# A change to a kernel

A Trainium2 kernel in raw Bass. Each change is traced through the code before it is run; then its result is given, and at the end why.

## The inputs

From the reference program:

~~~python
D_MODEL = 1024
BATCH = 1
SEQ = 512
DEPTH = 2
GRID_W = 64
CTX_LEN = 256
HEAD_DIM = 64
MIX_HALF = D_MODEL // 2
N_MOD = 9
D_FF = ((8 * D_MODEL // 3 + 127) // 128) * 128
EPS = 1e-6
ROPE_THETA = 10000.0
NEG = -1e30
N_EVEN = (DEPTH + 1) // 2
N_ODD = DEPTH // 2
A_HEADS = MIX_HALF // HEAD_DIM
A_KV_HEADS = A_HEADS // 4
WINDOW = 128
A_BLOCK = 128
A_W = A_HEADS * HEAD_DIM
A_KV = A_KV_HEADS * HEAD_DIM
B_GROUPS = MIX_HALF // HEAD_DIM
B_CHUNK = 128
B_W = B_GROUPS * HEAD_DIM
EVEN_SPLIT = [A_W, A_W + A_KV, A_W + 2 * A_KV, A_W + 2 * A_KV + B_W]
EVEN_IN = A_W + 2 * A_KV + 2 * B_W
EVEN_MIX = A_W + B_W
POOL_WINDOWS = (2, 4, 8, 16)
C_GROUPS = len(POOL_WINDOWS)
C_W = MIX_HALF
C_GROUP_W = C_W // C_GROUPS
D_HEADS = MIX_HALF // HEAD_DIM
D_W = D_HEADS * HEAD_DIM
NA_ROWS = 8
NA_COLS = 16
ODD_SPLIT = [C_W, C_W + D_W, C_W + 2 * D_W]
ODD_IN = C_W + 3 * D_W
ODD_MIX = C_W + D_W
DEPTH_2 = 1
HEAD_DIM_2 = 128
DN_HEADS = D_MODEL // 256
CONV_WIDTH = 4
CHUNK = 64
def setup_inputs(seed=0):
    out = dict(first_inputs(seed))
    for name, value in second_inputs(seed + 1).items():
        if name != "x":
            out[name + "_2"] = value
    return out
def setup_inputs(seed=0):
    import zlib
    import numpy as np
    out = dict(_drawn_inputs(seed))
    spreads = {}
    factors = {'ctx': 2.836,
     'a_q_gain': 8.0,
     'a_k_gain': 8.0,
     'a_sink': 8.0,
     'b_v_gain': 7.67,
     'b_bias': 3.44,
     'c_scale': 2.851,
     'd_q_gain': 8.0,
     'd_k_gain': 8.0,
     'd_rpb': 8.0,
     'norm_w_2': 5.685,
     'dn_dt_bias_2': 8.0,
     'dn_norm_w_2': 8.0,
     'q_norm_w_2': 8.0,
     'k_norm_w_2': 8.0}
    for name, (base, spread) in spreads.items():
        noise = np.random.default_rng([zlib.crc32(name.encode()), seed]).standard_normal(out[name].shape)
        drawn = base * np.exp(spread * noise) if base else spread * noise
        out[name] = jnp.asarray(drawn.astype(out[name].dtype))
    for name, factor in factors.items():
        out[name] = (out[name] * factor).astype(out[name].dtype)
    return out
~~~

## The kernel

This version passes the check below. Parts that the changes do not touch are left out, as marked.

~~~python
import concourse.bass as bass
from concourse import mybir
import math
import numpy as np
from contextlib import ExitStack
P = 128
D = 1024
KD = D // P
TX, TC = 512, 256
T = TX + TC
TZ = T + 2
ZROW = T + 64
# ... lines 13 to 18 left out
FORMED = (1, 2)
# ... lines 20 to 25 left out
UNITS = 7
# ... lines 27 to 55 left out
        self.n, self.stage, self.k = n, stage, k
# ... lines 57 to 64 left out
        self.first = k == 0 and stage.name.endswith("up0")
        self.made = (3, 4, 2) if k == 1 and stage.name.endswith("up0") else (0, 1, 2)
        self.order = (0, 1, 2, 3, 4, 6, 5) if self.first else tuple(range(UNITS))
def plan():
    stages = []
    for f in range(4):
        for i, (_, pairs) in enumerate(PARTS[f]):
            up = (pairs, KD, "formed") if f in FORMED else (2 * pairs, KD, "full+" if f < 3 else "x")
            stages += [Stage(f"ffn{f}_up{i}", *up),
                       Stage(f"ffn{f}_down{i}", KD, pairs, "full" if f < 3 else "own_x")]
        if f == 0:
            stages += [Stage("ev_qkv", 7, KD, "full+"), Stage("ev_uv", 8, KD, "full+"),
                       Stage("ev_out", 8, KD, "full")]
# ... lines 78 to 88 left out
def stream(stages):
# ... lines 90 to 96 left out
    def mods_beside(s, k):
# ... lines 98 to 101 left out
        formed = s.name[:4] in [f"ffn{f}" for f in FORMED]
# ... lines 103 to 115 left out
def build(nc, t):
    f32, f32r = mybir.dt.float32, mybir.dt.float32r
    ALU, ACT, AX = mybir.AluOpType, mybir.ActivationFunctionType, mybir.AxisListType
    STAGES = plan()
    ST = {s.name: s for s in STAGES}
    TILES, ADA, MODS = stream(STAGES)
    PROD, NTILES = TILES[ADA_START:], len(TILES)
    ctx = ExitStack()
    with ctx:
# ... lines 125 to 314 left out
        f_made, snapped, f_read, f_gate, f_silu = [S(x) for x in
            ("weight_forms_made", "products_copied", "products_read", "gates_scaled", "gates_silu")]
        n_sd, NORM_OF_FFN = S("norm_sd"), [0, 2, 3, 5]
        def done(n, step=None):
            tile = TILES[n]
            return tile.p + (tile.steps if step is None else tile.order.index(step) + 1)
        DR, SILU, last_in, slot, banks = {}, {}, {}, 1, {}
        DUOS = []
        READS, COPIES = [0], [0]
        for tile in PROD:
            if isinstance(tile, Pair):
                s = tile.s = len(DUOS)
                DUOS.append(tile)
# ... lines 328 to 359 left out
            if tile.stage.name == "od_out" and tile.k in (2, 3, 4):
                slot, first_slot = (2, slot) if tile.k == 2 else (3, first_slot) if tile.k == 3 else (1 - slot, None)
                if tile.k == 4:
                    slot = TILES[tile.n - 4].slot
# ... lines 364 to 389 left out
        class Load:
# ... lines 391 to 395 left out
            def raw(self, a=0, b=None):
                at = self.at % WMAX
                return raw[:, self.at // WMAX, at + a:at + (self.words if b is None else b)]
            def lo(self, a=0, b=None):
                at = self.at % WMAX
                return rawl[:, self.at // WMAX, at + a:at + (self.words if b is None else b)]
        def down_of_formed(stage):
            return stage.name[:4] in [f"ffn{f}" for f in FORMED] and "_down" in stage.name
# ... lines 404 to 430 left out
        SPLITS, OWN, SUMS_AT = {}, {}, {}
        for tile, a, b in zip(PROD, PROD[1:] + [None], PROD[2:] + [None, None]):
# ... lines 433 to 438 left out
            if tile.stage is ST["ffn2_down5"] and b.stage is ST["od_in_x"]:
                SPLITS[n] = [(b.n, 0), (b.n + 1, 0)] if b.k == 0 else []
            before = TILES[tile.stage.n[-1] + 1] if tile.stage.n[-1] + 1 < NTILES else None
            if isinstance(before, Pair):
                sums, units = ((6, {6: (0, 1), 7: (2, 3)}) if tile.stage is ST["ev_out"] else
                               (1, {1: (0, 1), 2: (2, 3)}) if before.first else (2, {4: (0, 1), 6: (2, 3)}))
                SPLITS[n] += [(before.n, i) for i in units.get(tile.k, ())]
                if tile.k == sums:
                    SUMS_AT[n] = before.s
# ... lines 448 to 450 left out
        for tile in PROD:
            if isinstance(tile, Pair):
                OWN[tile.n] = [4, 5, 6] if TILES[tile.n - 1].stage is not tile.stage else []
# ... lines 454 to 471 left out
        for n, beside in MODS.items():
            tile = TILES[n]
# ... lines 474 to 481 left out
        def acc(n, a, b):
            at = TILES[n].slot * TILES[n].stage.pitch + TILES[n].stage.origin
# ... lines 484 to 491 left out
        def load_tile(sp, n, src):
            tile = TILES[n]
# ... lines 494 to 521 left out
            eng.wait_ge(raw_loaded[load.half], load.landed)
        def unit_raw(n, i):
            tile = TILES[n]
            if i in (1, 2, 3):
                return made_w[:, tile.made[i - 1], :]
            load = tile.up if i in (4, 6) else tile.gate
            return load.raw(0, UNIT) if i in (0, 4) else load.raw(UNIT, WMAX)
        def unit_lo(n, i):
            tile = TILES[n]
            if i in (1, 2, 3):
                return made_l[:, tile.made[i - 1], :]
            load = tile.up if i in (4, 6) else tile.gate
            return load.lo(0, UNIT) if i in (0, 4) else load.lo(UNIT, WMAX)
        def hi_of(n, i=0):
            tile = TILES[n]
            count = UNIT if isinstance(tile, Pair) else tile.words
            return wh[:, HI_AT[n, i]:HI_AT[n, i] + count]
        def lo_of(n, i=0):
            return unit_lo(n, i) if isinstance(TILES[n], Pair) else TILES[n].load.lo()
        def split_hi(act, n, i=0):
            tile = TILES[n]
            if isinstance(tile, Pair):
                if i in (0, 5, 6):
                    landed(act, tile.up if i == 6 else tile.gate)
                else:
                    act.wait_ge(f_made, 4 * tile.s + {1: 1, 4: 2, 2: 3, 3: 4}[i])
                x = unit_raw(n, i)
            else:
                landed(act, tile.load)
                x = tile.load.raw()
            if HI_WAIT[n, i]:
                act.wait_ge(tile_done, HI_WAIT[n, i])
            nc.scalar.activation(hi_of(n, i), x, ACT.Copy).then_inc(w_hi, 1)
        def split_lo(dve, n, i=0):
            tile = TILES[n]
            dve.wait_ge(w_hi, SPLIT_NO[n, i])
            if isinstance(tile, Pair):
                dve.wait_ge(f_made, 4 * tile.s + (3 if i < 2 else 4))
                x = unit_raw(n, i)
            else:
                x = tile.load.raw()
            nc.vector.tensor_tensor(lo_of(n, i), x, hi_of(n, i), ALU.subtract).then_inc(w_lo, 1)
        def hi_beside(act, n):
            for m, i in SPLITS[n]:
                split_hi(act, m, i)
# ... lines 567 to 573 stand in the diff
                split_lo(dve, m, i)
        def chunk_products(stage, n, q, xh, xl):
            at = TILES[n].slot * stage.pitch
            hi, lo = hi_of(n), lo_of(n)
            segs = ((0, TC, TC), (TC, TX + 2, 512)) if TILES[n].unnormed else stage.segs
            for j, (w, x) in enumerate(((hi, xh), (hi, xl), (lo, xh))):
                for s, e, to in segs:
                    last = nc.tensor.matmul(
                        psum[:, at + to:at + to + e - s],
                        w[:, q * P:(q + 1) * P], x[:, q, s:e],
                        start=(q == 0 and j == 0), stop=(q == stage.chunks - 1 and j == 2))
            return last
        def weights_ready(pe, n):
            pe.wait_ge(w_lo, SPLIT_NO[n, 0])
            if TILES[n].free:
                pe.wait_ge(*TILES[n].free)
        def products(pe, stage, xh, xl, ready=None, side=None, then=None, own_ready=None, freed=None, first=0, early=None, end=None):
            if ready:
                first = 2
                pair = stage.n[0:2]
                for q in range(stage.chunks):
                    ready(q)
                    for n in pair:
                        if q == 0:
                            weights_ready(pe, n)
                        last = chunk_products(stage, n, q, xh, early if early is not None and q < NEARLY else xl)
                        if q == stage.chunks - 1:
                            last.then_inc(tile_done, 1)
                    if side:
                        side(q)
            own = first
            for k in range(first, end or stage.tiles):
                n = stage.n[k]
                weights_ready(pe, n)
                for q in range(stage.chunks):
                    if own_ready and k == own:
                        own_ready(q)
                    last = chunk_products(stage, n, q, xh, xl)
                    if freed and k == stage.tiles - 1 and q < stage.chunks - 1:
                        last.then_inc(freed, 1)
                last.then_inc(tile_done, 1)
                if then:
                    then(k)
        def act_tiles(act, stage, use=None):
            for k, n in enumerate(stage.n):
# ... lines 619 to 625 left out
        def drain_row(dve, stage, n, dst, lead=0):
# ... lines 627 to 637 left out
        def drain_to(dve, stage, dst, lead=0, norm=None, then=None):
            def use(n, k):
                if norm is not None and k == 0:
# ... lines 641 to 645 left out
        def residual(dve, stage, gate, n, k):
            dve.wait_ge(tile_done, done(n))
            for g, s, e, a in stage.parts:
                x, col = acc(n, a, a + e - s), gate(k, g)
                if col is None:
# ... lines 651 to 655 left out
        def drain_residual(dve, stage, gate, norm=None, split=None):
            def use(n, k):
                residual(dve, stage, gate, n, k)
                if k >= 1:
# ... lines 660 to 663 left out
                    if norm is not None:
# ... lines 665 to 674 left out
            if norm is not None:
# ... lines 676 to 753 left out
        def operand_lo(dve, k, c, scale, shifts=None):
            if (c % 4 == 0 if shifts is None else shifts) and k in NORM_SHIFT:
# ... lines 756 to 771 left out
            raw_form, scale = forms(c // 2)[0], norm_scale(k)
            first, second = (EVEN, ODD)[c % 2]
            act.wait_ge(mod_done, MOD_OF_NORM[k])
            nc.scalar.activation(raw_form[:, second, 0:HF], h[:, c, P:TX], ACT.Copy, scale=scale(c, 0))
            nc.scalar.activation(raw_form[:, first, TC:HF], h[:, c, 0:P], ACT.Copy, scale=scale(c, 0))
            nc.scalar.activation(raw_form[:, first, 0:TC], h[:, c, TX:T], ACT.Copy, scale=scale(c, 1)).then_inc(z_in, 1)
        def z_shifts(pool, k, c):
            layer, kind = NORM_SHIFT[k]
            raw_form = forms(c // 2)[0]
            first, second = (EVEN, ODD)[c % 2]
            nc.gpsimd.tensor_copy(raw_form[:, first, HF:FW], mod[:, layer, kind, c, :])
            nc.gpsimd.tensor_copy(raw_form[:, second, HF:FW], mod[:, layer, kind, c, :]).then_inc(z_shift, 1)
        def z_first(dve, k, m):
            x = forms(m)[0]
            dve.wait_ge(z_in, KD * FORM_NORMS[k] + 2 * m + 1)
            dve.wait_ge(z_shift, KD * FORM_NORMS[k] + 2 * m + 1)
            nc.vector.tensor_tensor(x[:, 6], x[:, 5], x[:, UNITS + 1], ALU.subtract).then_inc(z_made, 1)
        def z_sums(dve, k, m):
            x, base = forms(m)[0], 16 * FORM_NORMS[k]
            dve.wait_ge(z_in, KD * FORM_NORMS[k] + 2 * m + 2)
            dve.wait_ge(z_shift, KD * FORM_NORMS[k] + 2 * m + 2)
            nc.vector.tensor_tensor(x[:, 4], x[:, 3], x[:, UNITS + 1], ALU.subtract).then_inc(z_made, 1)
            dve.wait_ge(z_made, base + made_at(k, m, 1))
            nc.vector.scalar_tensor_tensor(x[:, 2], x[:, 6], -1.0, x[:, 3], ALU.mult, ALU.subtract).then_inc(z_made, 1)
            dve.wait_ge(z_made, base + made_at(k, m, 3))
            nc.vector.scalar_tensor_tensor(x[:, 1], x[:, 2], -1.0, x[:, 0], ALU.mult, ALU.subtract).then_inc(z_made, 1)
        def made_at(k, m, i):
            return 4 * m + i
        def z_hi(act, k, m):
            x, z = forms(m)
            act.wait_ge(z_made, 16 * FORM_NORMS[k] + made_at(k, m, 4))
            nc.scalar.activation(z[:, UNITS:2 * UNITS], x[:, 0:UNITS], ACT.Copy).then_inc(n_hi, 1)
        def z_lo(dve, k, m):
            x, z = forms(m)
            dve.wait_ge(z_made, 16 * FORM_NORMS[k] + made_at(k, m, 4))
            dve.wait_ge(n_hi, forms_at(k, m))
            nc.vector.tensor_tensor(z[:, 0:UNITS], x[:, 0:UNITS], z[:, UNITS:2 * UNITS], ALU.subtract).then_inc(n_z, 1)
        def z_group_hi(act, k, g):
            x, z = forms(3)
            a, b = GROUPS[g]
            act.wait_ge(z_made, 16 * FORM_NORMS[k] + made_at(k, 3, (1, 3, 4)[g]))
            nc.scalar.activation(z[:, UNITS + a:UNITS + b], x[:, a:b], ACT.Copy).then_inc(n_hi, 1)
        def z_group_lo(dve, k, g):
            x, z = forms(3)
            a, b = GROUPS[g]
# ... lines 817 to 823 stand in the diff
            f5, f6, f3 = [made_w[:, room, :] for room in pair.made]
            to, x, y, step, made = ((f5, u1, u2, 1, 0), (u1, u1, g1, None, 1), (f6, f5, g1, 2, 1), (f3, f6, g2, 3, 3))[i]
            before = [x.n for x in DUOS[:s] if step and x.made[step - 1] == pair.made[step - 1]]
            landed(dve, pair.up if i == 0 else pair.gate)
            if made:
# ... lines 829 to 835 stand in the diff
                operand_hi(act, k, c)
                square(act, k, c, stage.tokens)
            return use
        def squares_of(act, k, stage):
            def use(n, c):
                act.wait_ge(drained, DR[n])
                square(act, k, c, stage.tokens)
            return use
        def norm_sums(pe, k):
            if k == 0:
                pe.wait_ge(x_sq, 6)
                for a in range(T // P):
                    to = NPS[k] + zcol(a).start
                    last = nc.tensor.matmul(psum[:, to:to + P], ssx[:, a:a + 1].to_broadcast([P, P]), ident[:],
                                            start=True, stop=True)
                last.then_inc(n_sum, 1)
                return
            pe.wait_ge(n_add, KD * k)
            for g, s, e, a in norm_parts(k):
                for i in range(s, e, 256):
                    to = NPS[k] + a + i - s
                    last = nc.tensor.matmul(psum[:, to:to + 256], ones[:], scr[:, SQ_ALL, i:i + 256],
                                            start=True, stop=True)
            last.then_inc(n_sum, 1)
        def norm_first(k):
            return TC if NORM_TOKENS[k] == TX else 0
        def norm_logs(act, k):
            act.wait_ge(n_sum, k + 1)
            at = norm_first(k)
            nc.scalar.activation(rf[:, at:T], psum[:, NPS[k] + at:NPS[k] + T], ACT.Ln,
                                 bias=eps_c[:, 0:1], scale=1.0 / D).then_inc(n_sd, 1)
        def norm_roots(act, k):
            at = norm_first(k)
            act.wait_ge(n_sd, k + 1)
            nc.scalar.activation(rf[:, at:T], rf[:, at:T], ACT.Exp, scale=-0.5).then_inc(n_r, 1)
        def norm_factors(dve, k):
            dve.wait_ge(n_r, k + 1)
        SUMS_BEHIND = {0: 3, 1: 2, 2: 3, 3: 2, 4: 3, 5: 1, 6: 3}
        def beside_first(pe, k):
            return dict(ready=lambda q: pe.wait_ge(n_z, OPERAND_SPLITS[k] + q + 1),
                        side=lambda q: beside(pe, k, q))
        def beside(pe, k, q):
            if k == 0 and q == 0:
                ada_columns(pe, 2)
# ... lines 880 to 933 left out
        def ffn_parts(f):
            return [(ST[f"ffn{f}_up{i}"], ST[f"ffn{f}_down{i}"], f * NJ + at) for i, (at, _) in enumerate(PARTS[f])]
        def ffn_pe(pe, f):
            k = NORM_OF_FFN[f]
            for up, down, pairs in ffn_parts(f):
                if f in FORMED:
# ... lines 940 to 951 left out
        def formed_products(pe, up, norm):
            def step_of(n, step, ms):
                pair = TILES[n]
# ... lines 955 to 972 left out
            for n in up.n:
                if not TILES[n].first:
# ... lines 975 to 981 left out
                pe.wait_ge(*TILES[n].sums_free)
# ... lines 983 to 986 left out
        def formed_act(act, f, up, pairs):
            for k, n in enumerate(up.n):
                pair = TILES[n]
                s, jj = pair.s, pairs + k
                second = s and DUOS[s - 1].first
# ... lines 992 to 996 left out
                def copy(to, step, read, read_first, at=0):
                    other, last = DUOS[s + at], DUOS[s + at - 1] if s + at else None
# ... lines 999 to 1004 left out
                    norm_logs(act, NORM_OF_FFN[f])
                else:
                    for i in OWN[n]:
                        split_hi(act, n, i)
                if not second:
                    copy(s_a, 0, 3, 1)
                if pair.first:
                    norm_roots(act, NORM_OF_FFN[f])
                if not pair.first and not second:
                    copy(s_b, 1, 2, 4)
                paired = len(units) == UNITS
                if paired:
                    split(1)
                if not pair.first:
                    copy(s_u, 2, 1, 5)
                if paired:
                    split(2)
                act.wait_ge(f_gate, now + 1)
                nc.scalar.activation(fgate[:, 1, 0:HF], fgate[:, 1, 0:HF], ACT.Silu,
                                     bias=fgate[:, 1, HF:HF + 1]).then_inc(f_silu, 1)
                split(3)
                if pair.first:
                    copy(s_a, 0, 3, 1, 1)
                act.wait_ge(f_gate, now + 2)
                nc.scalar.activation(fgate[:, 0, 0:TC], fgate[:, 0, 0:TC], ACT.Silu, bias=fgate[:, 0, HF + 1:FW])
                nc.scalar.activation(fgate[:, 0, TC:HF], fgate[:, 0, TC:HF], ACT.Silu,
                                     bias=fgate[:, 0, HF:HF + 1]).then_inc(silu_done, 1)
                act.wait_ge(f_gate, now + 3)
                nc.scalar.activation(fhidh[:, k, HF:T], fup[:, 1, 0:HF], ACT.Copy).then_inc(f_silu, 1)
                split(1)
                if pair.first:
                    copy(s_b, 1, 2, 4, 1)
                act.wait_ge(f_read, READS[s + 1])
                nc.scalar.activation(fhidh[:, k, 0:HF], fup[:, 0, 0:HF], ACT.Copy).then_inc(hid_hi, 1)
                if f == FORMED[0] and k == 1 and pairs == f * NJ:
                    c_rows_act(act, 1)
        def formed_dve(dve, f, up, pairs):
            late = []
            for k, n in enumerate(up.n):
                pair = TILES[n]
                s, jj = pair.s, pairs + k
                bank = lambda step: psum[:, pair.banks[step] * 512:pair.banks[step] * 512 + FW]
                gate, val, r = fgate, fup, (rf[:, 0:HF], rf[:, HF:T])
                before = DUOS[s - 1] if s else pair
                paired = isinstance(TILES[n + 1], Pair)
# ... lines 1050 to 1056 stand in the diff
                    dve.wait_ge(tile_done, done(n, step))
                def add(to, a, b, count):
                    nc.vector.tensor_tensor(to, a, b, ALU.add).then_inc(f_read, 1)
                    dve.wait_ge(f_read, read0 + count)
                def hidden_lo(k, jj, half):
                    at = slice(half * HF, half * HF + HF)
                    if half:
                        dve.wait_ge(f_silu, 2 * s + 2)
                    else:
                        dve.wait_ge(hid_hi, jj + 1)
                    ins = nc.vector.tensor_tensor(fhidl[:, k, at], val[:, half, 0:HF], fhidh[:, k, at], ALU.subtract)
                    if not half:
                        ins.then_inc(hid_done, 1)
                if pair.first:
                    made(0, 1, 2)
                    norm_factors(dve, NORM_OF_FFN[f])
                    ready(2)
                    dve.wait_ge(snapped, COPIES[s] + 1)
                    add(s_u[:], s_a[:], bank(2), 1)
                    add(s_b[:], s_u[:], bank(1), 2)
                    split_lo(dve, *later[0])
                    ready(3)
                    add(gate[:, 1], s_b[:], bank(3), 3)
                else:
                    own = [4, 5, 6] if OWN[n] or before.first else [2, 3, 4, 5, 6]
                    for i in own[:2]:
                        split_lo(dve, n, i)
                    for k0, jj0 in late:
                        hidden_lo(k0, jj0, 0)
                    for i in own[2:]:
                        split_lo(dve, n, i)
                    made(0, 1, 2)
                    ready(3)
                    dve.wait_ge(snapped, COPIES[s] + 3)
                    add(gate[:, 1], bank(3), s_u[:], 1)
                nc.vector.tensor_tensor(gate[:, 1, 0:HF], gate[:, 1, 0:HF], r[1], ALU.mult).then_inc(f_gate, 1)
                made(3)
                if not pair.first:
                    split_lo(dve, *later[0])
                ready(4)
                if pair.first:
                    add(val[:, 1], bank(4), s_b[:], 4)
                    add(val[:, 0], bank(4), s_u[:], 5)
                else:
                    add(val[:, 1], bank(4), s_b[:], 2)
                link(dve, "dve", nc.vector.scalar_tensor_tensor(val[:, 1, 0:HF], val[:, 1, 0:HF], -1.0, r[1],
                                                                ALU.mult, ALU.mult))
                split_lo(dve, *later[1])
                ready(5)
                if pair.first:
                    nc.vector.tensor_copy(gate[:, 0, HF:FW], bank(5)[:, HF:FW])
                    nc.vector.tensor_tensor(gate[:, 0, 0:HF], bank(5)[:, 0:HF], r[0], ALU.mult).then_inc(f_gate, 1)
                    for i in (2, 3):
                        split_lo(dve, n + 1, i)
                else:
                    add(gate[:, 0], bank(5), s_a[:], 3)
                    nc.vector.tensor_tensor(gate[:, 0, 0:HF], gate[:, 0, 0:HF], r[0], ALU.mult).then_inc(f_gate, 1)
                dve.wait_ge(f_silu, 2 * s + 1)
                nc.vector.scalar_tensor_tensor(val[:, 1, 0:HF], val[:, 1, 0:HF], val[:, 1, HF:HF + 1],
                                               gate[:, 1, 0:HF], ALU.subtract, ALU.mult).then_inc(f_gate, 1)
                dve.wait_ge(f_gate, gate0 + 3)
                ready(6)
                if pair.first:
                    add(val[:, 0], bank(6), val[:, 0], 6)
                    up1, shift = val[:, 0, 0:HF], val[:, 0]
                else:
                    up1, shift = bank(6)[:, 0:HF], bank(6)
                link(dve, "dve", nc.vector.scalar_tensor_tensor(val[:, 0, 0:HF], up1, -1.0, r[0], ALU.mult, ALU.mult))
                hidden_lo(k, jj, 1)
                dve.wait_ge(silu_done, jj + 1)
                for part, col in ((slice(0, TC), HF + 1), (slice(TC, HF), HF)):
                    ins = nc.vector.scalar_tensor_tensor(val[:, 0, part], val[:, 0, part], shift[:, col:col + 1],
                                                         gate[:, 0, part], ALU.subtract, ALU.mult)
                ins.then_inc(f_read, 1)
                late = [(k, jj)]
                if not paired:
                    dve.wait_ge(f_read, READS[s + 1])
                    hidden_lo(k, jj, 0)
        def formed_pool(pool, f):
            k = NORM_OF_FFN[f]
            first = DUOS[(f - FORMED[0]) * NJ]
            pool.wait_ge(mod_done, MOD_OF_NORM[k])
            if f == FORMED[0]:
                pool.wait_ge(drained, DR[EO.n[0]])
            else:
# ... lines 1142 to 1147 stand in the diff
                pool.wait_ge(tile_done, done(EO.n[-1]))
                for c in range(KD - 2, KD):
# ... lines 1150 to 1155 stand in the diff
            for c, n in enumerate(stage.n):
                hi_beside(act, n)
                if c in (3, 5, 7):
                    z_hi(act, k, c // 2 - 1)
                if c == KD - 1:
                    if in_place:
                        act.wait_ge(tile_done, done(n))
                        z_forms(act, k, KD - 2)
                    else:
                        z_group_hi(act, k, 0)
                    for i in OWN[after]:
                        split_hi(act, after, i)
                act.wait_ge(drained, DR[n])
                if not (in_place and c == KD - 2):
                    z_forms(act, k, c)
                square_apart(act, k, c)
            for g in range(0 if in_place else 1, 3):
                z_group_hi(act, k, g)
        def form_dve(dve, k, stage, gate):
            after = TILES[stage.n[-1] + 1].n
            in_place = not down_of_formed(stage)
            for c, n in enumerate(stage.n):
                if c in (2, 4, 6):
                    z_first(dve, k, c // 2 - 1)
                    z_sums(dve, k, c // 2 - 1)
                if c == KD - 1 and not in_place:
                    z_first(dve, k, 3)
                if in_place and c in (0, KD - 1):
                    lo_beside(dve, n)
                    residual(dve, stage, gate, n, c)
                else:
                    residual(dve, stage, gate, n, c)
                    lo_beside(dve, n)
                if c in (3, 5, 7):
                    z_lo(dve, k, c // 2 - 1)
            for i in OWN[after]:
                split_lo(dve, after, i)
            if in_place:
                z_first(dve, k, 3)
            z_sums(dve, k, 3)
            last_square(dve, k)
            for g in range(3):
                z_group_lo(dve, k, g)
        NORMED_IN_TILE = (range(0, 4), range(0, 0), range(4, 8), range(0, 0))
        def ffn_act(act, f):
            k, layer, s = NORM_OF_FFN[f], f // 2, 2 * (f % 2)
            for up, down, pairs in ffn_parts(f):
                def silu(n, j):
# ... lines 1204 to 1206 left out
                    if f == 3 and TILES[n].unnormed:
# ... lines 1208 to 1212 left out
                    if f == 3 and TILES[n].unnormed:
# ... lines 1214 to 1225 left out
                if f in FORMED:
# ... lines 1227 to 1229 left out
                if down is ffn_parts(f)[-1][1] and AFTER_FFN[f] in FORM_NORMS:
                    form_act(act, AFTER_FFN[f], down)
                    continue
                act_tiles(act, down, next_operand(act, AFTER_FFN[f], down) if down is ffn_parts(f)[-1][1] else None)
        def ffn_dve(dve, f):
            k, layer, s = NORM_OF_FFN[f], f // 2, 2 * (f % 2)
            tok = ffn_parts(f)[0][0].tokens
            for up, down, pairs in ffn_parts(f):
                def hidden(n, j):
                    jj, b = j // 2, j // 2 % 2
                    p, gate = scr[:, 2 + b, 0:tok], scr[:, b, 0:tok]
                    if f == 3 and TILES[n].unnormed:
# ... lines 1242 to 1279 left out
                if f in FORMED:
# ... lines 1281 to 1284 left out
                last = down is ffn_parts(f)[-1][1]
# ... lines 1286 to 1664 left out
        EQ, EU, EO = ST["ev_qkv"], ST["ev_uv"], ST["ev_out"]
# ... lines 1666 to 1700 left out
            pool.dma_start(ev_mask[:], t["c_ev_mask"]).then_inc(ev_mask_in, 16)
            for i, u in enumerate(EUNITS):
                if i < 4:
                    pool.wait_ge(eq_hi, EQ_HI)
                else:
                    pool.wait_ge(at_pc, i - 3)
                nc.gpsimd.tensor_tensor(u.place[u.beside], u.query, u.place[u.r], ALU.subtract).then_inc(zq_lo, 1)
        class EvenUnit:
            def __init__(self, u, hd, n):
                self.u, self.hd, self.n = u, hd, n
                r = self.r = slice(hd % 2 * 64, hd % 2 * 64 + 64)
                self.beside = slice(64 - r.start, 128 - r.start)
                g, s = hd // 4, slice(n * P, (n + 1) * P)
                self.place = zq[:, hd % 2 * 2 + n % 2, :]
                lo, hi = (max(n - 1, 0), min(n + 1, 3)) if n < 4 else (0, -1)
                self.local = (hi - lo + 1) * P
                self.keys = [((kh[:, g, TX:T], kl[:, g, TX:T]), 256, 256)]
                if self.local:
                    near = slice(lo * P, (hi + 1) * P)
                    self.keys.append(((kh[:, g, near], kl[:, g, near]), 512, self.local))
                self.own_s = 1024 if u < SECOND_S or u % 2 else 0
                self.masks, self.mask_pe = None, []
                if u >= SECOND_S:
                    self.mask_pe = [(512, 0)] * (0 < n < 4) + [(512 + (n > 0) * P + P, P)] * (n < 3)
                elif n in (1, 2):
                    self.masks = (self.scores(512, 3 * P).rearrange("p (a k) -> p a k", a=3)[:, 0:3:2, :],
                                  ev_mask[:].rearrange("p (a k) -> p a k", a=2))
                elif n < 4:
                    self.masks = (self.scores(512 + (n == 0) * P, P), ev_mask[:, (n == 0) * P:(n == 0) * P + P])
                tiles = [4, 5] + list(range(lo, hi + 1))
                self.vals = [vdup[:, x, g, hd % 2, :] for x in tiles]
                self.c0, self.w, self.k = 256, len(tiles) * P, u % 4
                self.factor = 12 + 12 * (hd // 2) + 2 * n + hd % 2
                self.query, self.pair_out = ev[r, QROW + hd // 2, s], ev[:, QROW + hd // 2, s]
            def scores(self, c, w):
                return psum[:, self.own_s + c:self.own_s + c + w]
            def probs(self):
                return ev_s[:, self.u % 2, 0:self.w]
        SECOND_S = 32
        EUNITS = [EvenUnit(12 * m + 2 * n + j, 2 * m + j, n) for m in range(4) for n in range(6) for j in range(2)]
        NE = total["u"] = len(EUNITS)
        EV_TURNS = 5
        def at(first, later):
            return {(5 * k - 5 + later if k else first): k for k in range(8)}
# ... lines 1745 to 1751 stand in the diff
        CAT_STEPS = {31: 0, 33: 1, 39: 2, 42: 3, 44: 4, 47: 5, 48: 6}
        def chunks_at(i):
            return (1, 2, 1, 2, 2)[(i - 1) % 5] if i else 2
        def item_sums(pe, row, at, pick, sem, sq):
            for a in range(6):
                c = E_SUM + at + a * pick.shape[-1]
                last = token_sums(c, sq[:, a * P:(a + 1) * P], pick)
            last.then_inc(sem, 1)
        def qk_sums(pe, i):
            pe.wait_ge(e_sq, i + 1)
            if i:
                pe.wait_ge(e_root, i)
            if i < 2:
                item_sums(pe, KROW + i, 6 * i, sel64[:, 18:19], e_sum, esq[:, i % 2])
            else:
                item_sums(pe, QROW + i - 2, 12 * i - 12, sel64[:, 18:20], e_sum, esq[:, i % 2])
        def vv_sums(pe, m):
            pe.wait_ge(v_sq, m + 1)
            if m == 0:
                pe.wait_ge(e_root, 6)
            item_sums(pe, VVROW + m, 64 + 12 * m, sel64[:, 18:20], v_sum, esq[:, m % 2])
        def qk_square(act, i):
            row = KROW + i if i < 2 else QROW + i - 2
            act.wait_ge(drained, DR[EQ.n[row]])
            if i >= 2:
                act.wait_ge(e_sum, i - 1)
            nc.scalar.activation(esq[:, i % 2], ev[:, row, :], ACT.Square).then_inc(e_sq, 1)
        def qk_root(act, i):
            act.wait_ge(e_sum, i + 1)
            if i < 2:
                nc.scalar.activation(er[:, 6 * i:6 * i + 6], psum[:, E_SUM + 6 * i:E_SUM + 6 * i + 6], ACT.Sqrt,
                                     bias=eps_c[:, 0:1], scale=1.0 / 64).then_inc(e_root, 1)
            else:
                c = 12 * i - 12
                nc.scalar.activation(er[:, c:c + 12], psum[:, E_SUM + c:E_SUM + c + 12], ACT.Sqrt,
                                     bias=eps_c[:, 2:3], scale=1.0).then_inc(e_root, 1)
        def qk_factor(dve, i):
            dve.wait_ge(e_root, i + 1)
            if i < 2:
                nc.vector.reciprocal(er[:, 6 * i:6 * i + 6], er[:, 6 * i:6 * i + 6]).then_inc(e_r, 1)
            else:
                c = 12 * i - 12
                link(dve, "dve", nc.vector.reciprocal(er[:, c:c + 12], er[:, c:c + 12]))
                nc.vector.tensor_scalar(er[:, 48 + c:60 + c], er[:, c:c + 12], -1.0, None, ALU.mult).then_inc(e_r, 1)
# ... lines 1796 to 1837 left out
        def chunks_pe(pe, run, count):
            for s, k, q in run.take(count, True):
                n = s.n[k]
                if q == 0:
                    weights_ready(pe, n)
                last = chunk_products(s, n, q, zh, zl)
                if q == s.chunks - 1:
                    last.then_inc(tile_done, 1)
        def beside_act(act, run, i, count):
            row = lambda k: ev[:, VVROW + k, :]
            if i in DRAIN:
                k = DRAIN[i]
# ... lines 1850 to 1875 left out
        def beside_dve(dve, run, i, count):
            row = lambda k: ev[:, VVROW + k, :]
            if i in DRAIN:
                k = DRAIN[i]
# ... lines 1880 to 1949 left out
        def even_pe(pe):
# ... lines 1951 to 1962 left out
            for turn in range(EV_TURNS):
# ... lines 1964 to 1982 left out
                chunks_pe(pe, run, 3)
# ... lines 1984 to 1988 left out
                u = EUNITS[i]
                pe.wait_ge(zq_lo, i + 1)
                if u.hd == 4:
                    pe.wait_ge(ek_lo, EK_LO + 2)
                if i == SECOND_S:
                    pe.wait_ge(drained, all_drained(EU))
                elif i:
                    pe.wait_ge(at_e, i if i < SECOND_S else i - 1)
                for (k_hi, k_lo), c, w in u.keys:
                    masks = u.mask_pe if c == 512 else []
                    nc.tensor.matmul(u.scores(c, w), u.place, k_hi, start=True, stop=False)
                    last = nc.tensor.matmul(u.scores(c, w), u.place, k_lo, start=False, stop=not masks)
                    for at, m in masks:
                        last = nc.tensor.matmul(u.scores(at, P), ident[:], ev_mask[:, m:m + P], start=False,
                                                stop=(at, m) == masks[-1])
                last.then_inc(at_qk, 1)
            def transposes(i):
                u = EUNITS[i]
                if i < SECOND_S:
                    pe.wait_ge(at_p, i + 1)
                else:
                    pe.wait_ge(at_e, i + 1)
                if i >= 1:
                    pe.wait_ge(at_pc, i)
                for j in range(len(u.vals)):
                    last = nc.tensor.transpose(psum[:, E_PT + j * P:E_PT + (j + 1) * P],
                                               u.probs()[:, j * P:(j + 1) * P], ident[:])
                last.then_inc(at_t, 1)
            def values(i):
                pair = EUNITS[i:i + 2]
                pe.wait_ge(at_pc, i + 2)
                if i >= 2:
                    pe.wait_ge(at_o, i)
                tiles = len(pair[0].vals)
                for j in range(tiles):
                    for u in pair:
                        last = nc.tensor.matmul(psum[u.r, E_OUT:E_OUT + P], u.vals[j],
                                                ev_pt[:, u.u % 2, j * P:(j + 1) * P],
                                                start=j == 0, stop=j == tiles - 1)
                if i >= SECOND_S:
                    pe.wait_ge(at_p, i + 2)
                    for u in pair:
                        last = nc.tensor.matmul(psum[u.r, E_INV:E_INV + P], rinv[:, u.k:u.k + 1].to_broadcast([P, 64]),
                                                ident[:], start=True, stop=True)
# ... lines 2033 to 2045 stand in the diff
            for i in range(SECOND_S + 1, NE + 2):
                if i + 1 < NE:
                    score(i + 1)
                if i % 2:
                    values(i - 3)
                if i <= NE:
                    transposes(i - 1)
                if i in MIX_STEPS:
                    mix_pe(pe, MIX_STEPS[i])
            def chunk_there(q):
                pe.wait_ge(ev_cat_lo, CAT_CHUNKS.index(q) + 1)
            products(pe, EO, zh, zl, ready=chunk_there)
        def even_act(act):
            def along(n, k):
                if k == 0:
                    norm_logs(act, 1)
                    norm_roots(act, 1)
                if k in (3, 4, 6):
                    qk_root(act, {3: 0, 4: 1, 6: 2}[k])
                if k != 2:
                    qk_square(act, k if k < 2 else k - 1)
            act_tiles(act, EQ, along)
            run = Along(EU)
            def query_hi(i):
                u = EUNITS[i]
                return nc.scalar.activation(u.place[u.r], u.query, ACT.Copy)
            for turn in range(EV_TURNS):
                if turn < 3:
                    qk_root(act, turn + 3)
                beside_act(act, run, turn - EV_TURNS, 3)
                if turn in (2, 3):
                    act.wait_ge(e_rope, turn)
                    nc.scalar.activation(kh[:, turn - 2, :], ev[:, KROW + turn - 2, :], ACT.Copy).then_inc(ek_hi, 1)
                if turn == 3:
                    for i in range(4):
                        last = query_hi(i)
                    last.then_inc(eq_hi, 1)
            for i in range(NE + 2):
                if i < NE:
                    u = EUNITS[i]
                    act.wait_ge(at_s, i + 1)
                    nc.scalar.activation(u.probs(), u.scores(u.c0, u.w), ACT.Exp, bias=nmx[:, u.k:u.k + 1],
                                         scale=er[:, u.factor:u.factor + 1],
                                         accum_out=rsum[:, u.k:u.k + 1]).then_inc(at_e, 1)
                    nc.scalar.activation(esink[:, u.k:u.k + 1], cols[:, SINK + u.hd:SINK + u.hd + 1], ACT.Exp,
# ... lines 2091 to 2105 left out
                beside_act(act, run, i, chunks_at(i))
# ... lines 2107 to 2110 left out
        def even_dve(dve):
# ... lines 2112 to 2171 left out
            for i in range(NE + 2):
# ... lines 2173 to 2182 left out
                if i - 1 in VV_STEPS:
                    vv_rows_dve(dve, VV_STEPS[i - 1])
                if i - 1 in MIX_STEPS:
                    mix_dve(dve, MIX_STEPS[i - 1])
                beside_dve(dve, run, i, chunks_at(i - 1) if i else 0)
# ... lines 2188 to 2193 left out
        OX, OKV0, OKV, OO = ST["od_in_x"], ST["od_in_kv0"], ST["od_in_kv"], ST["od_out"]
# ... lines 2195 to 2402 left out
        def odd_pe(pe):
# ... lines 2404 to 2424 left out
            for turn, count in enumerate(OD_BEFORE):
# ... lines 2426 to 2431 left out
                chunks_pe(pe, run, count)
# ... lines 2433 to 2681 left out
        DI, DZ, GD = ST["dn_in"], ST["dn_z"], ST["gates_dn"]
        SW = [ST[f"swa{hd}_in"] for hd in range(4)]
        BD, SZ, GS, BS, OU = ST["br_dn"], ST["swa_z"], ST["gates_swa"], ST["br_swa"], ST["out"]
# ... lines 2685 to 2696 left out
        def along_pe(pe, run, count, then=None):
            for s, k, q in run.take(count):
# ... lines 2699 to 2701 left out
                xh, xl = (odnh, odnl) if s is BD else (zh, zl)
# ... lines 2703 to 2755 left out
        def dn_pool(pool):
            pool.wait_ge(drained, all_drained(ST["ffn3_down2"]))
# ... lines 2758 to 3368 left out
        def swa_dve(dve):
            def drain(s, k):
                n = s.n[k]
                if s is BD:
# ... lines 3373 to 3376 left out
                elif s is SZ:
# ... lines 3378 to 3496 left out
        def _(sp):
            start_sp(sp)
            sources = {"ev_qkv": t["ev_in"], "ev_out": t["ev_out"], "od_out": t["od_out"],
                       "dn_in": t["w2_dn"], "dn_z": t["w2_z"], "swa_z": t["w2_sz"], "gates_dn": t["w2_ga"],
                       "br_dn": t["w2_bd"], "br_swa": t["w2_bs"], "out": t["w2_out"]}
            def source(tile, half=0):
                name, k = tile.stage.name, tile.k
                if name.startswith("ffn"):
                    f, i = int(name[3]), int(name[-1])
                    if f in FORMED and "_up" in name:
# ... lines 3507 to 3523 left out
        def _(pool):
            start_pool(pool)
            even_pool(pool)
            for f in FORMED:
# ... lines 3528 to 3576 left out
        for first in heads:
# ... lines 3578 to 3626 left out
def lay_out(inp):
# ... lines 3628 to 3632 left out
    first = [0, 2, 1, 3]
# ... lines 3634 to 3641 left out
    for i in FORMED:
# ... lines 3643 to 3650 left out
    a["ev_out"] = tiles(np.concatenate([f["ev_w_out"][0][512:], f["ev_w_out"][0][:512]]), KD)
# ... lines 3652 to 3701 left out
~~~

## The check

Each version is built for the chip and then run in the instruction-level simulator with its race detector on. The run must end, and the outputs must be finite and agree with the reference within bounds. A version can fail by a data race, a semaphore race, a deadlock, NaN or inf, wrong values, a read of memory that it has not written, or a refusal by the build. The simulator fills memory that was never written with NaN and refuses most reads of bytes that still belong to an earlier tile.

## Change 1, to the kernel above

~~~diff
--- before.py
+++ after.py
@@ -567,7 +567,7 @@
         def lo_beside(dve, n):
             for j in MODS[n]:
                 mod_rows(dve, j)
-            if n in SUMS_AT:
+            if n in SUMS_AT and TILES[n].stage is ST["ev_out"] or n in SUMS_AT and not DUOS[SUMS_AT[n]].first:
                 for i in range(4):
                     weight_sum(dve, SUMS_AT[n], i)
             for m, i in SPLITS[n]:
@@ -817,7 +817,11 @@
             dve.wait_ge(z_made, 16 * FORM_NORMS[k] + made_at(k, 3, 4))
             dve.wait_ge(n_hi, forms_at(k, 3, g))
             nc.vector.tensor_tensor(z[:, a:b], x[:, a:b], z[:, UNITS + a:UNITS + b], ALU.subtract).then_inc(n_z, 1)
-        def weight_sum(dve, s, i):
+        def weight_sums(pool, s):
+            for i in range(4):
+                pool.wait_ge(f_made, 4 * s + i)
+                weight_sum(pool, s, i, nc.gpsimd)
+        def weight_sum(dve, s, i, engine=nc.vector):
             pair = DUOS[s]
             g1, g2 = pair.gate.raw(0, UNIT), pair.gate.raw(UNIT, WMAX)
             u1, u2 = pair.up.raw(0, UNIT), pair.up.raw(UNIT, WMAX)
@@ -829,7 +833,7 @@
                 dve.wait_ge(f_made, 4 * s + made)
             if before:
                 dve.wait_ge(tile_done, done(before[-1], step))
-            nc.vector.tensor_tensor(to, x, y, ALU.add).then_inc(f_made, 1)
+            engine.tensor_tensor(to, x, y, ALU.add).then_inc(f_made, 1)
         def next_operand(act, k, stage):
             def use(n, c):
                 act.wait_ge(drained, DR[n])
@@ -1050,7 +1054,7 @@
                 later = [x for x in SPLITS[n] if not (paired and x[1] >= 2)]
                 read0, gate0 = READS[s], 3 * s
                 def made(*which):
-                    if paired:
+                    if paired and not pair.first:
                         for i in which:
                             weight_sum(dve, s + 1, i)
                 def ready(step):
@@ -1142,6 +1146,8 @@
                 pool.wait_ge(tile_done, done(first.n - KD - 1))
             for c in range(KD - 2 if f == FORMED[0] else KD):
                 z_shifts(pool, k, c)
+            if f != FORMED[0]:
+                weight_sums(pool, first.s)
             for c in range(1, NQUEUED + 1):
                 queue_square(pool, k, c)
             if f == FORMED[0]:
@@ -1150,6 +1156,7 @@
                     z_shifts(pool, k, c)
                 pool.wait_ge(cb_in, queued(k, NQUEUED))
                 c_rows(pool, 1)
+            weight_sums(pool, first.s + 1)
         def form_act(act, k, stage):
             after = TILES[stage.n[-1] + 1].n
             in_place = not down_of_formed(stage)
@@ -1745,7 +1752,7 @@
         DRAIN, CUBE, TANH, GELU = at(-3, 0), at(-2, 1), at(-2, 2), at(-1, 3)
         VV_SQUARE, VV_GAIN, VV_SUM = [{i: k for i, k in x.items() if k < 4} for x in (at(-1, 3), at(0, 4), at(1, 5))]
         VV_ROOT = 15
-        VV_STEPS = {16 + a: a for a in range(6)}
+        VV_STEPS = {17 + a: a for a in range(6)}
         MIX_STEPS = {34 + s: s for s in range(12)}
         CAT_ROWS = [QROW, QROW + 1, QROW + 2, UROW, UROW + 1, UROW + 2, UROW + 3, QROW + 3]
         CAT_CHUNKS = [4, 5, 6, 0, 1, 2, 3, 7]
@@ -2033,13 +2040,16 @@
                 last.then_inc(at_pv, 2)
             for i in range(SECOND_S + 1):
                 score(i)
-                chunks_pe(pe, run, chunks_at(i))
+                if i not in DRAIN:
+                    chunks_pe(pe, run, chunks_at(i))
                 if i in VV_SUM:
                     vv_sums(pe, VV_SUM[i])
                 if i >= 3 and i % 2:
                     values(i - 3)
                 if i >= 1:
                     transposes(i - 1)
+                if i in DRAIN:
+                    chunks_pe(pe, run, chunks_at(i))
                 if i in VV_STEPS:
                     vv_rows_pe(pe, VV_STEPS[i])
             score(SECOND_S + 1)
~~~

### Trace

1. The hunks, in order.
 - `lo_beside`: DVE runs `weight_sum` for a `SUMS_AT` entry only in `ev_out`, or when that pair is not `first`.
 - New `weight_sums(pool, s)`: four sums, each behind a wait on `f_made`. `weight_sum` takes an engine. Buffers are `made_w` and `raw`.
 - `engine.tensor_tensor(...)` replaces `nc.vector.tensor_tensor`.
 - `made` in `formed_dve` does nothing for a `first` pair.
 - `formed_pool`: sums of `first.s` when f is 2, after the `z_shifts`.
 - `formed_pool`: sums of `first.s + 1` at the end, for both f.
 - `VV_STEPS` goes from 16..21 to 17..22.
 - `even_pe`: at i in `DRAIN`, `chunks_pe` moves behind `vv_sums`, `values` and `transposes`.

2. Which engine makes each pair's sums? FFN1's first pair is s=0, made by DVE beside `ev_out` at k=6, as before. s=1 is Pool's. s=2 is DVE's, from `made` in pair 1, which is not `first`. Later pairs are DVE's; a later part's opening pair has `first` false because its stage does not end in `up0`. FFN2's first pair and the one after are Pool's. Nothing is made twice or left out: `if paired and not pair.first` drops exactly the s+1 sums that Pool takes, step 3 included.

3. Can `f_made` take increments from two engines out of order? Pool for s=1 waits for 4, 5, 6, 7 before its four increments, so DVE's four for s=0 come first. DVE's first sum for s=2 has `made` 0, hence no `f_made` wait of its own. In pair 1, however, `own = [4, 5, 6]` because `before.first` holds, and `for i in own[:2]: split_lo(dve, n, i)` precedes `made(0, 1, 2)`. That split waits `4 * tile.s + 4` = 8, all of Pool's increments. For FFN2, Pool waits `4 * first.s`, after the last FFN1 sum; its own next pair follows on the same queue, and DVE's return has the same guard. Each wait value has one producer, so the counts remain ordered.

4. Order inside Pool's four sums. Sum 1 overwrites u1, which sum 0 reads; sum 2 reads f5; sum 3 reads f6. The Trainium skill's GPSIMD page warns that consecutive Pool instructions do not hold the eight cores together, and that a completion wait is needed where one reads partitions that a different core wrote. `pool.wait_ge(f_made, 4 * s + i)` is such a completion wait, and each increment rides on the sum itself.

5. Is the operation legal on Pool? Both inputs and the output are SBUF slices of `raw` and `made_w`, and no PSUM is touched. It is a plain elementwise add; Pool already runs `tensor_tensor` subtracts in `even_pool`. Contention with DVE over the shared SBUF port costs only time.

6. Were waits lost with the DVE calls? DVE no longer executes `landed` for pair s+1, nor `tile_done` through `before`. `split_lo` of unit 0 waits `w_hi`, and ACT ran `landed` before that. Unit 1 writes `made_l[3]` behind f_made 4s+3, so Pool's `tile_done` wait for that room is covered through sum 0. Units 2 and 3 wait for 4s+4, which includes the wait on `first`'s step 3 for shared room 2 (`made` (3, 4, 2) against (0, 1, 2)). ACT's reads have their own values, `{1: 1, 4: 2, 2: 3, 3: 4}`, matching the order f5, u1, f6, f3.

7. Can a raw slot be refilled while Pool still reads it? The refill waits in `load_tile` are left out. Units 4, 5 and 6, the late reads of both loads, are split behind 4s+4 on DVE, so a release after those splits also follows Pool's last read. Pool's `landed` wait happens before that release, so a later load cannot confuse it.

8. Can Pool's position deadlock FFN1? DVE in the first pair stops at `split_lo(dve, *later[0])` for f_made 4(s+1)+3. Pool reaches s=1 after the queued squares, `cb_in` and `c_rows(pool, 1)`. The squares precede the norm sums, which precede this DVE point, so no circle shows there. Sum 3 needs only step 3 of the first pair, and DVE's two earlier splits of the next pair need only three sums. ACT's `c_rows_act(act, 1)` comes at k=1, after these sums; whether Pool's `c_rows` waits for that is in left-out lines, and nothing printed suggests it.

9. FFN2's first pair: ACT at down tile k=1 needs f_made 4s+1. Pool does the shifts and then these sums before any `queue_square`, so it does not wait on squares that ACT would issue after k=1. Pool's opening wait is `done(first.n - KD - 1)`, the last up tile, which is already behind. The room waits name FFN1 pairs, all finished before the down stage ends its first tile. No circle here.

10. `even_pe`. `DRAIN` is -3, 0, 5, 10, 15, 20, 25, 30. A take stops at the end of its tile, so five turns of 3 give 14 chunks and i=0 adds 2, so the second chunk at i=0 completes tile 1; i=1..5 add 1, 2, 1, 2, 2, reaching 24, so the last chunk at i=5 completes tile 2 (24). Each drain at i therefore waits for chunks of PE's own trip i. The `run` takes keep their order, so accumulation is unaltered.

11. Could the move make a circle? At i=5 PE now waits, before the chunks, for `at_pc` 4 in `values(2)` and for `at_p` 5 and `at_pc` 4 in `transposes(4)`. If DVE or ACT produced either only after `beside_dve(5)` or `beside_act(5)`, those drains would hold PE. In the loops the attention work is placed before the beside calls; lines 2091 to 2105 and 2173 to 2182 are left out, as are the tails after the beside calls. `at_e` and the exponential clearly come first. No printed line puts `at_p` or an older `at_pc` behind the drain.

12. `VV_STEPS`: the last sum is at i=15 and `VV_ROOT` is 15; rows now begin at 17 on PE and 18 on DVE (`if i - 1 in VV_STEPS`), ending at 22 and 23. PE and DVE use the same dictionary, so counts agree. Mixing starts at 34. At i=20 DVE takes PE's row of trip 19, already issued, before its drain.

13. Weighing: the riskiest new access is Pool's in-place write of u1 beside ACT and DVE splits, closed by the `f_made` waits in `split_hi` and `split_lo`. The remaining risk is deadlock from the moved chunks or Pool's queue position in unseen lines. The forecast is a pass.

Verdict before the run: it passes the check (chance of passing: 73 in 100).

### Result

The version passed the check. It also gave the right result on a Trainium2 chip.

## Why change 1 passed

A near version deadlocked:

~~~text
DeadlockException: Deadlock detected!
simulate(): machine quiescent with 54 timeline(s) still parked — deadlock:
  core 0 I-1567: parked on SemWait { wait: SyncWait { sync_type: semaphore, id: 110, ant_name: Some("tile_done"), wait_mode: sem_ge_imm, wait_value: Some(111), wait_reg: None }, receive_overhead_ns: 35 }
  core 0 I-20300: parked on SemWait { wait: SyncWait { sync_type: semaphore, id: 125, ant_name: Some("norm_added"), wait_mode: sem_ge_imm, wait_value: Some(16), wait_reg: None }, receive_overhead_ns: 29 }
[cut]
~~~

From that version to this one:

~~~diff
--- before.py
+++ after.py
@@ -1151,5 +1151,4 @@
             for c in range(1, NQUEUED + 1):
                 queue_square(pool, k, c)
-            weight_sums(pool, first.s + 1)
             if f == FORMED[0]:
                 pool.wait_ge(tile_done, done(EO.n[-1]))
@@ -1158,4 +1157,5 @@
                 pool.wait_ge(cb_in, queued(k, NQUEUED))
                 c_rows(pool, 1)
+            weight_sums(pool, first.s + 1)
         def form_act(act, k, stage):
             after = TILES[stage.n[-1] + 1].n
~~~

The version holds because of where Pool makes the second pair's sums in FFN1: `weight_sums(pool, first.s + 1)` comes after the `if f == FORMED[0]:` block.

Sum 3 of that pair writes room 2 (`made` (3, 4, 2)), which the first pair also uses (0, 1, 2). So `before` holds the first pair, and `dve.wait_ge(tile_done, done(before[-1], step))` makes Pool wait for its step 3. That product needs the formed operand. Its last quarter needs shifts 6 and 7: `z_first(dve, k, 3)` waits for `z_shift` at base + 7, `z_sums` at base + 8. Pool has issued only six, since the first loop is `range(KD - 2 ...)`.

In the near version the sums stood ahead of those two shifts, so Pool waited for a product that waited for Pool's own later instructions. The parked `tile_done` >= 111 is likely that Pool wait. The parked `norm_added` >= 16 matches `pe.wait_ge(n_add, KD * k)` with k = 2; `last_square(dve, k)` stands behind `z_first(dve, k, 3)`, where DVE stops with only six shifts issued.

The moved line puts both shifts first. The rule, that an engine's later instructions wait behind an unmet wait, comes from the code and the message. FFN2 issues all eight shifts before either set of sums.

The trace in hindsight. The forecast was right. Step 8 decided it, but only in part: it says "Sum 3 needs only step 3 of the first pair" and places s=1 after `c_rows(pool, 1)`, yet never names the two late `z_shifts` that step 3 depends on, which is the dependency the near version broke. Step 13 ranked the in-place u1 write as riskiest; queue position appears there only as a remaining risk. The count of 24 chunks in step 10 and f_made 8 in step 3 recount correctly. Steps 7, 8 and 11 rested partly on left-out lines: slot refills, `c_rows_act`, and the producers of `at_p` and `at_pc`. The passing run settles those doubts for this program in the simulator, and the right chip result agrees.

To carry over. When work with waits moves onto another engine's queue, list what that queue still has to issue after it, and check that no wait inside the moved work, including a buffer-reuse wait, depends on those later instructions.
